# A change to a kernel

A Trainium2 kernel in raw Bass for eight cores. Each change is traced through the code before it is run; then its result is given, and at the end why.

## The inputs

From the reference program:

~~~python
D_MODEL = 1024
BATCH = 8
SEQ = 8192
DEPTH = 1
DEC_BATCH = 16
DEC_SEQ = 4096
PAST_LEN = 128
GRID_W = 64
N_MEM = 256
F_GROUPS = 4
F_GROUP_DIM = 96
F_WIDTH = F_GROUPS * F_GROUP_DIM
NA_HEADS = 6
NA_HEAD_DIM = 64
NA_WIDTH = NA_HEADS * NA_HEAD_DIM
CA_HEADS = 4
CA_HEAD_DIM = 64
CA_WIDTH = CA_HEADS * CA_HEAD_DIM
NA_KH_MAX = 8
NA_KW = 16
NA_QBLK = 16
NA_KBLK = 32
N_BRANCH = 3
IN_SPLITS = (F_WIDTH, F_WIDTH, 3 * NA_WIDTH, NA_WIDTH, CA_WIDTH, CA_WIDTH, N_BRANCH * D_MODEL)
IN_WIDTH = F_WIDTH * 2 + NA_WIDTH * 4 + CA_WIDTH * 2 + N_BRANCH * D_MODEL
EPS = 1e-6
NEG = -1e30
kernel_name = "hybrid_fnet_natten_memory_encoder"
def setup_inputs(seed: int = 0) -> dict:
    key = jax.random.key(seed)
    ks = jax.random.split(key, 16)
    f32 = jnp.float32
    nrm = lambda k, shape, s: jax.random.normal(k, shape, f32) * s
    return {
        "x_prompt": nrm(ks[0], (BATCH, SEQ, D_MODEL), 1.0),
        "x_sample": nrm(ks[1], (DEC_BATCH, DEC_SEQ, D_MODEL), 1.0),
        "mem_prompt": nrm(ks[2], (BATCH, N_MEM, D_MODEL), 1.0),
        "mem_sample": nrm(ks[3], (DEC_BATCH, N_MEM, D_MODEL), 1.0),
        "g_norm": 1.0 + nrm(ks[4], (DEPTH, D_MODEL), 0.02),
        "w_in": nrm(ks[5], (DEPTH, D_MODEL, IN_WIDTH), D_MODEL ** -0.5),
        "na_rpb": nrm(ks[6], (DEPTH, NA_HEADS, 2 * NA_KH_MAX - 1, 2 * NA_KW - 1), 0.1),
        "g_mem": 1.0 + nrm(ks[7], (DEPTH, D_MODEL), 0.02),
        "w_mem_kv": nrm(ks[8], (DEPTH, D_MODEL, 2 * CA_WIDTH), D_MODEL ** -0.5),
        "w_f_out": nrm(ks[9], (DEPTH, F_WIDTH, D_MODEL), F_WIDTH ** -0.5),
        "w_na_out": nrm(ks[10], (DEPTH, NA_WIDTH, D_MODEL), NA_WIDTH ** -0.5),
        "w_ca_out": nrm(ks[11], (DEPTH, CA_WIDTH, D_MODEL), CA_WIDTH ** -0.5),
        "w_out": nrm(ks[12], (DEPTH, D_MODEL, D_MODEL), D_MODEL ** -0.5),
        "g_final": 1.0 + nrm(ks[13], (D_MODEL,), 0.02),
    }
~~~

## The kernel

This version passes the check below. Parts that the changes do not touch are left out, as marked.

~~~python
import numpy as np
from contextlib import ExitStack
import concourse.bass as bass
import concourse.mybir as mybir
from concourse.bass_utils import run_bass_kernel_spmd
F32 = mybir.dt.float32
BF16 = mybir.dt.bfloat16
AF = mybir.ActivationFunctionType
ALU = mybir.AluOpType
D = 1024
EPS = 1e-6
NCORES = 8
GM_OFF = 2432
SLACK = 4.0
# ... lines 15 to 20 stand in the diff
    def __len__(self):
        return len(self.a)
    def push(self, x):
        a = self.a
        a.append(x)
        i = len(a) - 1
        while i > 0:
            p = (i - 1) >> 1
            if a[p] <= x:
# ... lines 30 to 52 left out
class Pool:
    def __init__(self, name, aps, psum=False, fifo=False):
        self.name = name
        self.aps = aps
        self.psum = psum
        self.fifo = fifo
        self.free = [(0.0, i) for i in range(len(aps))]
        self.prev = [[] for _ in aps]
        self.waiting = []
        self.nseq = 0
        self.nextseq = 0
        self.raw = set()
class Tile:
    __slots__ = ('pool', 'buf', 'seq', 'w', 'r', 'users', 'left', 'fin', 'free_t', 'prev', 'ap', 'sem', 'want')
    def __init__(self, pool=None, ap=None, sem=None):
        self.pool = pool
        self.ap = ap
        self.buf = None
        self.w = []
        self.r = []
        self.users = []
        self.left = 0
        self.fin = 0.0
        self.free_t = 0.0
        self.prev = []
        self.sem = sem
        self.seq = 0
        self.want = None
        if pool is not None:
            self.seq = pool.nseq
            pool.nseq += 1
    @property
    def a(self):
        return self.ap if self.pool is None else self.pool.aps[self.buf]
class Unit:
# ... lines 88 to 94 stand in the diff
        self.es = es
        self.psem = {e: es.enter_context(nc.semaphore('prog_' + e)) for e in ['pe', 'act', 'dve', 'pool']}
        self.dsem = {}
        self.units = []
        self.hint = 0.0
    def hop(self, a, b):
        if a.sem is not None:
            return 0.1
        if a.eng == b.eng:
            return 0.0 if a.eng == 'pe' else 0.07
        return 0.27 if a.eng == 'pe' else 0.14
    def op(self, eng, fns, cost, reads=(), writes=(), adds=(), alloc=(), after=(), dma=None, nbytes=0, hint=None, mode=0):
        u = Unit()
        u.mode = mode
        uid = len(self.units)
        deps = set(after)
        for t in reads:
            deps.update(t.w)
            if t.pool is not None and t.pool.psum:
                deps.update(t.r)
        for t in writes:
            deps.update(t.w)
            deps.update(t.r)
        deps.discard(uid)
        tiles = []
        for t in list(reads) + list(writes) + list(adds) + list(alloc):
            if t not in tiles:
                tiles.append(t)
        for t in reads:
            t.r.append(uid)
        for t in writes:
            t.w = [uid]
            t.r = []
        for t in adds:
            t.w.append(uid)
        for t in tiles:
            t.users.append(uid)
        u.eng = eng
        u.fns = fns if isinstance(fns, list) else [fns]
        u.deps = deps
        u.cost = cost
        u.sem = dma
        u.nbytes = nbytes
        u.hint = self.hint if hint is None else hint
        u.tiles = tiles
        u.writes = list(writes) + list(adds)
        u.users = []
        u.fin = None
        u.done = False
        self.units.append(u)
        return uid
    def dma(self, eng, out, in_, nbytes, sem, reads=(), writes=(), adds=(), after=(), hint=None):
        fn = lambda e, out=out, in_=in_: e.dma_start(out=out(), in_=in_())
        return self.op(eng, fn, 0.0, reads=reads, writes=writes, adds=adds, after=after, dma=sem, nbytes=nbytes, hint=hint)
# ... lines 149 to 159 left out
    def _order(self):
# ... lines 161 to 169 left out
        for i in range(n - 1, -1, -1):
# ... lines 171 to 176 left out
            if u.sem is not None:
# ... lines 178 to 191 left out
        while left:
# ... lines 193 to 221 left out
            late = 0.0
# ... lines 223 to 225 left out
            for t in need:
# ... lines 227 to 237 left out
                if t in u.writes and f[0] > late:
                    late = f[0]
# ... lines 240 to 242 left out
            for t in u.writes:
                if t.pool is not None and t.buf is not None and t.free_t > late:
                    late = t.free_t
# ... lines 246 to 259 left out
            if u.sem is not None:
# ... lines 261 to 303 left out
    def emit(self):
# ... lines 305 to 308 left out
        for u in U:
            if u.sem is not None:
                name, t = u.sem
                u.sem = name if t is None else '%s_%d' % (name, t.buf)
                if u.sem not in self.dsem:
                    self.dsem[u.sem] = self.es.enter_context(nc.semaphore('d_' + u.sem))
# ... lines 315 to 317 left out
        for e in self.ENG:
            for i in order[e]:
                u = U[i]
                if u.sem is not None:
# ... lines 322 to 327 left out
        for e in self.ENG:
            L = lists[e]
            wd = {}
            for i in order[e]:
# ... lines 332 to 342 left out
                for k, v in need.items():
# ... lines 344 to 347 left out
                    L.append(lambda en, sem=sem, v=v: en.wait_ge(sem, v))
                for fn in u.fns[:-1]:
                    L.append(fn)
                if u.sem is not None:
                    sem = self.dsem[u.sem]
                    L.append(lambda en, fn=u.fns[-1], sem=sem: fn(en).then_inc(sem, 16))
                else:
                    sem = self.psem[e]
                    L.append(lambda en, fn=u.fns[-1], sem=sem: fn(en).then_inc(sem, 1))
            for k, v in list(cnt.items()) + list(dcnt.items()):
                if v > 0 and wd.get(k, 0) < v:
                    wd[k] = v
                    sem = self.psem[k] if k in self.psem else self.dsem[k]
                    L.append(lambda en, sem=sem, v=v: en.wait_ge(sem, v))
# ... lines 362 to 382 left out
def c_act(n):
    return 0.172 + n / 1200.0
def c_dve(n, per=1.0):
    return 0.155 + n / (960.0 * per)
def c_mm(n):
    return max(n, 62) / 2400.0 + 0.0025
# ... lines 389 to 392 left out
def _consts():
# ... lines 394 to 398 left out
    for kind, L, nb in (('p', 128, 1), ('s', 64, 2)):
        H = L // 2 + 1
        N = 64 * L
        r = np.arange(L)
        sc = 1.0 / np.sqrt(96.0 * N)
# ... lines 404 to 449 left out
def build_nc():
    nc = bass.Bass("TRN2", target_bir_lowering=False)
    dt_in = lambda name, shape: nc.dram_tensor(name, list(shape), F32, kind="ExternalInput").ap()
    xp = dt_in("xp", [8192, D])
    xs = dt_in("xs", [2, 4096, D])
    mem = dt_in("mem", [3, 256, D])
# ... lines 456 to 458 left out
    w_1 = dt_in("w_1", [128, 8 * 384])
    w_a = dt_in("w_a", [128, 8 * 2432])
    w_b = dt_in("w_b", [128, 8 * 3072])
    w_kv = dt_in("w_kv", [128, 8 * 512])
    w_y = dt_in("w_y", [128, 8 * D])
    w_o = dt_in("w_o", [128, 8 * D])
    cst = {k: dt_in("c_" + k, v.shape) for k, v in _consts().items()}
    ebd = dt_in("eb", [128, 6 * 14 * 64])
    yp = nc.dram_tensor("yp", [8192, D], F32, kind="ExternalOutput").ap()
    ys = nc.dram_tensor("ys", [2, 4096, D], F32, kind="ExternalOutput").ap()
    yT = nc.dram_tensor("yT", [385, 16384], BF16).ap()
    kmd = nc.dram_tensor("kmd", [3, 128, 512], BF16).ap()
    vmd = nc.dram_tensor("vmd", [3, 128, 520], BF16).ap()
    with ExitStack() as es:
        T = Trk(nc, es)
        def at(name, off, shape, dt):
            return nc.alloc_sbuf_tensor_at(name, list(shape), dt, offset=BASE + off)
        places = []
        def size(shape, dt):
            return int(np.prod(shape[1:])) * (2 if dt == BF16 else 4)
        def static(name, off, shape, dt):
            places.append((name, off, size(shape, dt)))
            return Tile(ap=at(name, off, shape, dt)[:], sem=name)
        def pool(name, offs, shape, dt, **k):
            for o in offs:
                places.append((name, o, size(shape, dt)))
            return Pool(name, [at('%s_%d' % (name, i), o, shape, dt)[:] for i, o in enumerate(offs)], **k)
        pair_t = [es.enter_context(nc.psum_tensor("pp%d" % i, [128, 1024], F32)) for i in range(2)]
        banks = [p[:, i * 512:(i + 1) * 512] for p in pair_t for i in range(2)]
        banks += [es.enter_context(nc.psum_tensor("ps%d" % i, [128, 512], F32))[:] for i in range(4)]
        PS = Pool('ps', banks, psum=True)
# ... lines 490 to 504 stand in the diff
            o = sm[0]
            sm[0] += (nbytes + 31) // 32 * 32
            return static(name, o, shape, dt)
        ident = small('ident', 256, [128, 128], BF16)
        gn_t = small('gn_t', 32, [128, 8], F32)
        gmm_t = small('gmm_t', 32, [128, 8], F32)
# ... lines 511 to 516 stand in the diff
        o = o_Y
        Wf1 = static('Wf1', o, [128, 8, 384], BF16); o += 6144
        cs96 = static('cs96', o, [96, 98], BF16); o += 224
        WFT = pool('WfT', [o, o + 1024], [96, 4, 128], BF16); o += 2048
        Wkv = static('Wkv', o, [128, 8, 512], BF16); o += 8192
        MT = pool('memT', [o, o + 4096], [128, 8, 256], BF16); o += 8192
# ... lines 523 to 534 stand in the diff
            return 'act' if cp_ctr[0] % 2 else 'dve'
        def uids_of(*names):
            out = []
            for i, u in enumerate(T.units):
                for t in u.tiles:
                    if (t.pool is not None and t.pool.name in names) or (t.pool is None and t.sem in names):
                        out.append(i)
                        break
            return out
        known = {}
        def users_at(off, n):
            key = (frozenset(x[0] for x in places if x[1] < off + n and off < x[1] + x[2]), len(T.units))
# ... lines 547 to 549 left out
        def later(name, off, shape, dt):
            return Tile(pool2(name, [off], shape, dt))
        def pool2(name, offs, shape, dt, **k):
            used = [users_at(o, size(shape, dt)) for o in offs]
            p = pool(name, offs, shape, dt, **k)
            for i in range(len(offs)):
                T.occupy(p, i, used[i])
            return p
        def load_cast(X1, parts, src, pre):
            spans, o = [], 0
            for tl, ap, w, sc, sct in parts:
                spans.append((o, o + w, tl, ap, sc, sct))
                o += w
            for p0 in range(0, o, 2048):
                p1 = min(o, p0 + 2048)
                pre()
                s = Tile(X1)
                T.dma('sp', lambda s=s, p0=p0, p1=p1: s.a[:, 16:16 + p1 - p0], lambda p0=p0, p1=p1: src[:, p0:p1], (p1 - p0) * 512, (X1.name, s), writes=[s])
                for a0, a1, tl, ap, sc, sct in spans:
                    c0, c1 = max(a0, p0), min(a1, p1)
# ... lines 570 to 578 stand in the diff
            for i in range(len(p.aps)):
                t0 = Tile(p)
                t0.want = i
                p.raw.add(i)
                T.op('pool', lambda e, t0=t0: fn(e, t0), 0.3, writes=[t0], hint=hint)
        def transpose_h(xn, hT, eng, dst_ap=None, adds=()):
            b = bank()
            bv = lambda: b.a.bitcast(BF16).rearrange("p (k t) -> p k t", k=8)
            T.op('pe', [lambda e, k=k: e.transpose(out=bv()[:, k, :], in_=xn.a[:, k * 128:(k + 1) * 128], identity=ident.a) for k in range(8)],
                 8 * c_mm(128), reads=[xn, ident], writes=[b], alloc=[hT])
            dst = (lambda: hT.a) if dst_ap is None else dst_ap
            if eng == 'act':
                T.op('act', lambda e: e.activation(out=dst(), in_=bv(), func=AF.Copy), c_act(1024), reads=[b], adds=[hT])
            else:
                T.op('dve', lambda e: e.tensor_copy(out=dst(), in_=bv()), c_dve(1024, 2.0), reads=[b], adds=[hT])
        def transpose_dma(dst, dst_ap, src, src_ap, nbytes, sem):
            T.op('sp', lambda e: e.dma_start_transpose(out=dst_ap(), in_=src_ap()), 0.0, reads=[src], writes=[dst], dma=(sem, dst), nbytes=2 * nbytes)
        T.hint = -100.0
        T.op('dve', lambda e: e.memset(mh.a, -0.5), 0.1, writes=[mh])
        T.dma('sp', lambda: gn_t.a, lambda: gn[:, :], 4096, ('gn', None), writes=[gn_t])
# ... lines 599 to 607 stand in the diff
            bv = lambda b=b: b.a.bitcast(BF16).rearrange("p (k t) -> p k t", k=8)
            T.op('pe', [lambda e, k=k, g=g, bv=bv: e.transpose(out=bv()[0:96, g, :], in_=Wf1.a[:, k, g * 96:(g + 1) * 96], identity=ident.a) for g in range(4)],
                 4 * c_mm(128), reads=[Wf1, ident], writes=[b], alloc=[wt])
            copy_op(alt(), lambda wt=wt: wt.a, lambda bv=bv: bv()[0:96, 0:4, :], 512, [b], writes=[wt])
            b2 = bank()
            T.op('pe', [lambda e, g=g, wt=wt, b2=b2: e.matmul(b2.a[:, g * 98:(g + 1) * 98], lhsT=wt.a[:, g, :], rhs=cs96.a, start=True, stop=True) for g in range(4)],
                 4 * c_mm(98), reads=[wt, cs96], writes=[b2])
            copy_op(alt(), lambda k=k: Wp.a[:, k, :].rearrange("p (ri g j) -> p g ri j", ri=2, g=4), lambda b2=b2: b2.a[:, 0:392].rearrange("p (g ri j) -> p g ri j", g=4, ri=2), 392, [b2], adds=[Wp])
        T.dma('sp', lambda: sgn.a, lambda: cst['sgn'][:, :], 512, ('sgn', None), writes=[sgn], hint=20.0)
        T.dma('sp', lambda: gmm_t.a, lambda: gmm[:, :], 4096, ('gmm', None), writes=[gmm_t], hint=20.0)
        for k in ('p', 's'):
            T.dma('sp', lambda k=k: f1[k].a.bitcast(F32), lambda k=k: cst['f1_' + k][:, :], 32768, ('f1' + k, None), writes=[f1[k]], hint=60.0)
        def load_R(pool_, kind, hint):
            n = KINDS[kind]['H'] * 128
            R = Tile(pool_)
            T.dma('sp', lambda: R.a[:, 0, 0:n].bitcast(F32), lambda: cst['r_' + kind][:, :], n * 256, ('R' + kind, None), adds=[R], hint=hint)
            T.op('dve', lambda e: e.tensor_scalar(out=R.a[:, 1, 0:n], in0=R.a[:, 0, 0:n], scalar1=sgn.a[:, 0:1], scalar2=None, op0=ALU.mult), c_dve(n, 4.0), reads=[R, sgn], adds=[R], hint=hint)
            return R
# ... lines 626 to 636 stand in the diff
            vt = Tile(VMT)
            for hp in range(2):
                b = bank()
                T.op('pe', [lambda e, k=k, hp=hp, b=b: e.matmul(b.a[:, 0:256], lhsT=Wkv.a[:, k, hp * 128:(hp + 1) * 128], rhs=mt.a[:, k, :], start=(k == 0), stop=(k == 7)) for k in range(8)],
                     8 * c_mm(256), reads=[mt, Wkv], writes=[b], alloc=[kt])
                copy_op('act', lambda hp=hp: kt.a[:, hp, :], lambda b=b: b.a[:, 0:256], 256, [b], adds=[kt])
            T.op('pool', lambda e: e.memset(vt.a[:, :, :, 64:65], 1.0), 0.3, adds=[vt])
            for ck in range(2):
                b = bank()
                T.op('pe', [lambda e, k=k, ck=ck, b=b: e.matmul(b.a[:, 0:256], lhsT=mt.a[:, k, ck * 128:(ck + 1) * 128], rhs=Wkv.a[:, k, 256:512], start=(k == 0), stop=(k == 7)) for k in range(8)],
                     8 * c_mm(256), reads=[mt, Wkv], writes=[b], alloc=[vt])
                copy_op('dve', lambda ck=ck: vt.a[:, ck, :, 0:64], lambda b=b: b.a[:, 0:256].rearrange("p (h d) -> p h d", h=4), 256, [b], adds=[vt])
            T.dma('sp', lambda: kmd[mi], lambda: kt.a.rearrange("p a b -> p (a b)"), 131072, ('kmd%d' % mi, None), reads=[kt], writes=[kmdt[mi]])
            T.dma('sp', lambda: vmd[mi], lambda: vt.a.rearrange("p a b c -> p (a b c)"), 133120, ('vmd%d' % mi, None), reads=[vt], writes=[vmdt[mi]])
        kmdt = [Tile() for _ in range(3)]
        vmdt = [Tile() for _ in range(3)]
        xp_c = xp.rearrange("(r c) d -> r (c d)", c=64)
# ... lines 654 to 687 stand in the diff
            col0 = 0 if kind == 'p' else 8192
            Gs = []
            T.hint = base
            for q in range(2):
# ... lines 692 to 707 stand in the diff
                        for i in range(nk):
                            k1 = k0 + i
                            both = 0 < k1 < H - 1
                            rv = lambda s, k1=k1: R.a[:, :, (k1 * 2 + s) * 64:(k1 * 2 + s) * 64 + 64]
                            fns.append(lambda e, i=i, k1=k1, b=b, G=G, bb=bb, both=both, rv=rv: e.matmul(b.a[0:98, i * 128:(i + 1) * 128].rearrange("p (d k) -> p d k", d=2), lhsT=G.a[:, bb * L + k1, :], rhs=rv(0), start=True, stop=not both))
# ... lines 713 to 745 stand in the diff
        gf_t = later('gf_t', o_R + 29184, [128, D], F32)
        n = 6 * 14 * 64
# ... lines 748 to 761 stand in the diff
        WinB = [later('WinB%d' % k, o_G + 512 + 6144 * k if k < 4 else o_G + 25088 + 6144 * (k - 4), [128, 3072], BF16) for k in range(8)]
        Wo = later('Wo', o_Y + 16384, [128, 8, D], BF16)
        Wf = later('Wf', o_Y, [128, 3, D], BF16)
        Wn = later('Wn', o_Y + 6144, [128, 3, D], BF16)
        Wc = later('Wc', o_Y + 12288, [128, 2, D], BF16)
        t_W = t_F2 + 30
        T.hint = t_W
        wh = [t_W]
        def step():
            wh[0] += 1.0
# ... lines 772 to 779 stand in the diff
        XE = pool2('xe', [o_XN + 32], [128, D + 1], F32)
        XN = pool2('xn', [o_XN + 4160], [128, D + 1], BF16)
        HT = pool2('hT', [o_XN + 6240 + 2048 * i for i in range(4)], [128, 8, 128], BF16)
        YB = pool2('ybuf', [o_XN + 14432 + 768 * i for i in range(2)], [128, 384], BF16)
        PC = pool2('Pc', [o_XN + 15968], [128, D], BF16)
        QT = pool2('qT', [o_XN + 18016, o_D + 49664, o_R + 15552], [128, 384], BF16)
        P4 = pool2('Pn', [o_R + 1536 * i for i in range(6)], [128, 6, 128], BF16, fifo=True)
        P5 = pool2('P5', [o_R + 9216], [128, 6, 128], BF16)
        VR = pool2('Vr', [o_R + 10752 + 800 * i for i in range(6)], [128, 6, 65], BF16)
        FT = pool2('FT', [o_X + 20544 + 2048 * i for i in range(2)], [128, 3, 128], BF16)
        NT = pool2('NT', [o_X + 21312 + 2048 * i for i in range(2)], [128, 3, 128], BF16)
        CT = pool2('CT', [o_X + 22080 + 2048 * i for i in range(2)], [128, 2, 128], BF16)
        XL = pool2('xl', [o_X + 4128 * i for i in range(2)], [128, D + 1], F32)
        T2 = pool2('th2', [o_X + 8256 + 2048 * i for i in range(4)], [128, 512], F32)
        MG = pool2('mrg', [o_X + 16448], [128, D], BF16)
        MTP = pool2('mT', [o_X + 18496], [128, D], BF16)
        KM = pool2('KmT', [o_KM], [128, 2, 256], BF16)
        VM = pool2('Vm', [o_KM + 1024], [128, 2, 4, 65], BF16)
        init(VR, lambda e, t: e.memset(t.a[:, :, 64:65], 1.0), t_W)
        init(P5, lambda e, t: e.memset(t.a, 0.0), t_W)
# ... lines 800 to 807 left out
        def run_seq(xa, ya, yc0, nt, mi, g0):
# ... lines 809 to 813 left out
            H, K, V = {}, {}, {}
            def front(t):
                x = Tile(XE)
                T.dma('sp', lambda: x.a[:, 0:D], lambda: xa[t * 128:(t + 1) * 128, :], 524288, ('xe', x), writes=[x])
                xn = Tile(XN)
                h = H[t] = Tile(HT)
                ss = rms(x, lambda: x.a, xn, alloc=[h])
# ... lines 821 to 842 left out
            def tile(t):
# ... lines 844 to 855 left out
                for tau in taus:
# ... lines 857 to 863 left out
                    for hp in range(3):
                        for par in range(2):
                            bb = (b0, b1)[par]
                            fns.append(lambda e, hp=hp, par=par, bb=bb, kt=kt, m=m, qo=qo, n1=n1: e.matmul(bb.a[0:m, hp * n1:(hp + 1) * n1], lhsT=kt.a[64 * par:64 * par + 64, hp, 0:m], rhs=q.a[64 * par:64 * par + 64, hp * 128 + qo:hp * 128 + qo + n1], start=True, stop=True))
                    T.op('pe', fns, 6 * 0.0275, reads=[kt, q], writes=[b0, b1], alloc=[P], mode=1)
                    for par in range(2):
                        bb = (b0, b1)[par]
# ... lines 871 to 882 left out
                nk = len(taus)
# ... lines 884 to 898 left out
                for hp in range(2):
                    for ck in range(2):
                        for par in range(2):
                            bb = (b0, b1)[par]
                            fns.append(lambda e, hp=hp, ck=ck, par=par, bb=bb: e.matmul(bb.a[:, (hp * 2 + ck) * 128:(hp * 2 + ck + 1) * 128], lhsT=km.a[64 * par:64 * par + 64, hp, ck * 128:(ck + 1) * 128], rhs=qc.a[64 * par:64 * par + 64, hp * 128:(hp + 1) * 128], start=True, stop=True))
                T.op('pe', fns, 8 * 0.0275, reads=[km, qc], writes=[b0, b1], alloc=[pc], mode=1)
                for par in range(2):
                    bb = (b0, b1)[par]
# ... lines 907 to 924 left out
                xl = Tile(XL)
                T.dma('sp', lambda: xl.a[:, 0:D], lambda: xa[t * 128:(t + 1) * 128, :], 524288, ('xl', xl), writes=[xl])
                mrg = Tile(MG)
                for half in range(2):
                    acc = None
                    for bi, (act_, W_, nkc) in enumerate(((f_, Wf, 3), (n_, Wn, 3), (c_, Wc, 2))):
                        col = bi * 1024 + half * 512
                        t2 = Tile(T2)
                        bg = bank()
                        ug = T.op('pe', mm8(bg, 512, h, col, W=WinB), 8 * c_mm(512), reads=[h] + WinB, writes=[bg], alloc=[t2])
                        T.op('act', lambda e, t2=t2, bg=bg: e.activation(out=t2.a, in_=bg.a, func=AF.Tanh, scale=0.5), c_act(512), reads=[bg], writes=[t2])
                        by = bank()
                        T.op('pe', [lambda e, kc=kc, by=by, act_=act_, W_=W_, half=half, nkc=nkc: e.matmul(by.a, lhsT=act_.a[:, kc, :], rhs=W_.a[:, kc, half * 512:(half + 1) * 512], start=(kc == 0), stop=(kc == nkc - 1)) for kc in range(nkc)],
                             nkc * c_mm(512), reads=[act_, W_], writes=[by], after=[ug])
                        T.op('dve', lambda e, t2=t2, by=by: e.scalar_tensor_tensor(out=t2.a, in0=t2.a, scalar=1.0, in1=by.a, op0=ALU.add, op1=ALU.mult), c_dve(512), reads=[t2, by], writes=[t2])
                        if bi == 0:
                            acc = t2
                        elif bi == 1:
                            T.op('dve', lambda e, t2=t2, acc=acc: e.tensor_tensor(out=acc.a, in0=acc.a, in1=t2.a, op=ALU.add), c_dve(512), reads=[acc, t2], writes=[acc])
                        else:
                            T.op('dve', lambda e, t2=t2, acc=acc, half=half: e.tensor_tensor(out=mrg.a[:, half * 512:(half + 1) * 512], in0=acc.a, in1=t2.a, op=ALU.add), c_dve(512), reads=[acc, t2], adds=[mrg])
                mt = Tile(MTP)
                transpose_dma(mt, lambda: mt.a.rearrange("p (k t) -> p k t", k=8), mrg, lambda: mrg.a, 262144, 'mT')
                for half in range(2):
# ... lines 949 to 955 stand in the diff
                T.dma('pool', lambda: ya[t * 128:(t + 1) * 128, :], lambda: xl.a[:, 0:D], 524288, ('out', xl), reads=[xl])
            for t in range(nt + 3):
                if t < nt:
                    T.hint = t_B + (g0 + t + 1) * T0
                    front(t)
                if t >= 3:
                    T.hint = t_B + (g0 + t - 2) * T0
                    tile(t - 3)
        run_seq(xp, yp, 0, 64, 0, 0)
# ... lines 965 to 1002 left out
~~~

## The check

Each version is built for the chip and then run in the instruction-level simulator with its race detector on. The run must end, and the outputs must be finite and agree with the reference within bounds. A version can fail by a data race, a semaphore race, a deadlock, NaN or inf, wrong values, a read of memory that it has not written, or a refusal by the build. The simulator fills memory that was never written with NaN and refuses most reads of bytes that still belong to an earlier tile.

## Change 1, to the kernel above

~~~diff
--- before.py
+++ after.py
@@ -15,6 +15,8 @@
 OFF = dict(gf=0, q=384, k=768, v=1152, gna=1536, qca=1920, gca=2176)
 BASE = 16512
 EPSCOL = 32.0 * EPS ** 0.5
+EPS_HI = 0.03173828125
+EPS_LO = (EPSCOL ** 2 - EPS_HI ** 2) ** 0.5
 class Heap:
     def __init__(self):
         self.a = []
@@ -88,7 +90,7 @@
     __slots__ = ('eng', 'fns', 'deps', 'cost', 'sem', 'hint', 'tiles', 'writes', 'nbytes', 'users', 'ndep', 'ready', 'fin', 'done', 'dl', 'mode')
 class Trk:
     ENG = ['pe', 'act', 'dve', 'pool', 'sp']
-    DMA_RATE = 340e3
+    DMA_RATE = 315e3
     DMA_LAT = 2.2
     def __init__(self, nc, es):
         self.nc = nc
@@ -490,15 +492,18 @@
         PAIR = Pool('pair', [p[:] for p in pair_t], psum=True)
         bank = lambda: Tile(PS)
         o_D, o_G, o_X, o_XN, o_HT, o_WP, o_Y, o_R, o_SM = 0, 50176, 100352, 125216, 129312, 137760, 144032, 176800, 210080
-        D_pool = pool('Dsp', [o_D], [128, 196, 2, 64], BF16)
-        G_pool = [pool('G%d' % q, [o_G + q * 25088], [128, 128, 98], BF16) for q in range(2)]
+        D_all = at('D_all', o_D, [128, 196, 2, 64], BF16)[:]
+        D_pool = [Pool('Dsp%d' % q, [D_all[:, 98 * q:98 * q + 98]]) for q in range(2)]
+        places += [('Dsp%d' % q, o_D + 25088 * q, 25088) for q in range(2)]
+        G_pool = [pool('G0', [o_G], [128, 128, 98], BF16), None]
+        MX = pool('mx', [o_G + 25088 + 8288 * i for i in range(3)], [128, 2072], F32)
         Y_pool = pool('Yst', [o_Y], [128, 2, 8192], BF16)
         R_pool = pool('R', [o_R], [128, 2, 65 * 2 * 64], BF16)
-        x_at = [o_X + 8288 * i for i in range(3)] + [o_G + 25088 + 8288 * i for i in range(3)]
-        X1 = pool('x1', x_at, [128, 2072], F32)
-        XN1 = pool('xn1', [o_XN + 2048 * i for i in range(2)], [128, D], BF16)
-        HT1 = pool('h1T', [o_HT + 2048 * i for i in range(3)], [128, 8, 128], BF16)
-        junk = static('junk', o_HT + 6144, [128, D + 1], BF16)
+        x_at = [o_X + 4160 * i for i in range(6)]
+        X1 = pool('x1', x_at, [128, 2066], BF16)
+        XN1 = pool('xn1', [o_XN + 96 + 2048 * i for i in range(2)], [128, D], BF16)
+        HT1 = pool('h1T', [o_HT + 96 + 2048 * i for i in range(3)], [128, 8, 128], BF16)
+        junk = static('junk', o_HT + 6240, [128, D + 2], BF16)
         Wp = static('Wp', o_WP, [128, 8, 392], BF16)
         sm = [o_SM]
         def small(name, nbytes, shape, dt):
@@ -511,6 +516,7 @@
         sgn = small('sgn', 4, [128, 1], F32)
         mh = small('mh', 4, [128, 1], F32)
         SS = Pool('ss', [small('ss%d' % i, 4, [128, 1], F32).ap for i in range(4)])
+        S2 = Pool('ss2', [static('s2%d' % i, o_HT + 8320 + 32 * i, [128, 2], F32).ap for i in range(4)])
         RD = Pool('rden', [small('rd%d' % i, 24, [128, 6], F32).ap for i in range(4)])
         o_KM = sm[0]
         f1 = {k: static('f1_' + k, o_KM + 256 * i, [128, 128], BF16) for i, k in enumerate(('p', 's'))}
@@ -523,12 +529,12 @@
         KMT = pool('kmt', [o, o + 1024], [128, 2, 256], BF16); o += 2048
         VMT = pool('vmt', [o, o + 1056], [128, 2, 4, 65], BF16); o += 2112
         cp_ctr = [0]
-        def copy_op(eng, out, in_, n, reads, writes=(), adds=(), per=1.0, hint=None, scale=None):
+        def copy_op(eng, out, in_, n, reads, writes=(), adds=(), per=1.0, hint=None, scale=None, slow=1.0):
             if eng == 'act':
                 sc = 1.0 if scale is None else scale
-                return T.op('act', lambda e: e.activation(out=out(), in_=in_(), func=AF.Copy, scale=sc), c_act(n), reads=reads, writes=writes, adds=adds, hint=hint)
+                return T.op('act', lambda e: e.activation(out=out(), in_=in_(), func=AF.Copy, scale=sc), slow * c_act(n), reads=reads, writes=writes, adds=adds, hint=hint)
             if scale is None:
-                return T.op('dve', lambda e: e.tensor_copy(out=out(), in_=in_()), c_dve(n, per), reads=reads, writes=writes, adds=adds, hint=hint)
+                return T.op('dve', lambda e: e.tensor_copy(out=out(), in_=in_()), slow * c_dve(n, per), reads=reads, writes=writes, adds=adds, hint=hint)
             return T.op('dve', lambda e: e.tensor_scalar(out=out(), in0=in_(), scalar1=scale, scalar2=None, op0=ALU.mult), c_dve(n, per), reads=reads, writes=writes, adds=adds, hint=hint)
         def alt():
             cp_ctr[0] += 1
@@ -570,9 +576,9 @@
                     if c0 < c1:
                         copy_op(alt(), lambda ap=ap, c0=c0, c1=c1, a0=a0: ap()[:, c0 - a0:c1 - a0], lambda s=s, c0=c0, c1=c1, p0=p0: s.a[:, 16 + c0 - p0:16 + c1 - p0], c1 - c0,
                                 [s] + ([sct] if sct is not None else []), adds=[tl], per=2.0, scale=sc)
-        def rms(x, xv, jk, alloc=()):
+        def rms(x, xv, jk, alloc=(), n=None):
             ss = Tile(SS)
-            T.op('act', lambda e: e.activation(out=jk.a, in_=xv(), func=AF.Square, scale=1.0 / 32, accum_out=ss.a), c_act(1024) + 0.2, reads=[x], writes=[jk, ss], alloc=alloc)
+            T.op('act', lambda e: e.activation(out=jk.a if n is None else jk.a[:, 0:n], in_=xv(), func=AF.Square, scale=1.0 / 32, accum_out=ss.a), c_act(1024) + 0.2, reads=[x], writes=[jk, ss], alloc=alloc)
             T.op('pool', lambda e: e.tensor_tensor(out=ss.a, in0=ss.a, in1=mh.a, op=ALU.pow), 0.62, reads=[ss, mh], writes=[ss])
             return ss
         def init(p, fn, hint=None):
@@ -599,9 +605,10 @@
         T.dma('sp', lambda: ident.a.bitcast(F32), lambda: cst['ident'][:, :], 32768, ('ident', None), writes=[ident])
         T.dma('sp', lambda: cs96.a.bitcast(F32), lambda: cst['cs96'][:, :], 18816, ('cs96', None), writes=[cs96])
         def eps_cols(p, hint):
-            init(p, lambda e, t: [e.memset(t.a[:, 0:16], EPSCOL), e.memset(t.a[:, 2064:2072], EPSCOL)][1], hint)
-        eps_cols(X1, -100.0)
-        load_cast(X1, [(Wf1, lambda k=k: Wf1.a[:, k, :], 384, gn_t.a[:, k:k + 1], gn_t) for k in range(8)], w_1, lambda: None)
+            init(p, lambda e, t: [e.memset(t.a[:, o:o + 1], v) for o, v in ((14, EPS_HI), (15, EPS_LO), (2064, EPS_HI), (2065, EPS_LO))][3], hint)
+        init(MX, lambda e, t: [e.memset(t.a[:, 0:16], EPSCOL), e.memset(t.a[:, 2064:2072], EPSCOL)][1])
+        eps_cols(X1, -90.0)
+        load_cast(MX, [(Wf1, lambda k=k: Wf1.a[:, k, :], 384, gn_t.a[:, k:k + 1], gn_t) for k in range(8)], w_1, lambda: None)
         for k in range(8):
             b = bank()
             wt = Tile(WFT)
@@ -626,11 +633,11 @@
         def memory(mi, hint):
             T.hint = hint
             mt = Tile(MT)
-            x = Tile(X1)
-            T.dma('sp', lambda: x.a[:, 16:2064], lambda: mem[mi].rearrange("(p two) d -> p (two d)", two=2), 1048576, ('x1', x), writes=[x])
+            x = Tile(MX)
+            T.dma('sp', lambda: x.a[:, 16:2064], lambda: mem[mi].rearrange("(p two) d -> p (two d)", two=2), 1048576, ('mx', x), writes=[x])
             for i in range(2):
                 xn = Tile(XN1)
-                ss = rms(x, lambda i=i: x.a[:, 15 + 1025 * i:1040 + 1025 * i], junk)
+                ss = rms(x, lambda i=i: x.a[:, 15 + 1025 * i:1040 + 1025 * i], junk, n=D + 1)
                 T.op('dve', lambda e, xn=xn, ss=ss, i=i: e.tensor_scalar(out=xn.a, in0=x.a[:, 16 + D * i:16 + D * i + D], scalar1=ss.a, scalar2=None, op0=ALU.mult), c_dve(1024, 1.7), reads=[x, ss], writes=[xn])
                 transpose_h(xn, mt, 'dve', dst_ap=lambda i=i: mt.a[:, :, i * 128:(i + 1) * 128])
             kt = Tile(KMT)
@@ -654,34 +661,30 @@
         xs_c = xs.rearrange("b (r c) d -> (b r) (c d)", c=64)
         TA = 1.85
         def stage_A(kind, base, X1):
-            Dt = Tile(D_pool)
+            Dt = [Tile(D_pool[q]) for q in range(2)]
             src = xp_c if kind == 'p' else xs_c
             for c in range(64):
                 T.hint = base + (c + 1) * TA
                 half = c % 2
                 if half == 0:
-                    x = Tile(X1)
-                    T.dma('sp', lambda x=x: x.a[:, 16:2064], lambda c=c: src[:, c * D:(c + 2) * D], 1048576, (X1.name, x), writes=[x])
-                xn = Tile(XN1)
-                ss = rms(x, lambda x=x, half=half: x.a[:, 15 + 1025 * half:1040 + 1025 * half], junk)
-                T.op('dve', lambda e, x=x, xn=xn, ss=ss, half=half: e.tensor_scalar(out=xn.a, in0=x.a[:, 16 + D * half:16 + D * half + D], scalar1=ss.a, scalar2=None, op0=ALU.mult), c_dve(1024, 1.7), reads=[x, ss], writes=[xn])
+                    x, ss, pp = Tile(X1), Tile(S2), Tile(PAIR)
+                    T.dma('pool', lambda x=x: x.a[:, 16:2064], lambda c=c: src[:, c * D:(c + 2) * D], 1048576, (X1.name, x), writes=[x])
+                T.op('act', lambda e, x=x, ss=ss, half=half: e.activation(out=junk.a, in_=x.a[:, 14 + 1026 * half:1040 + 1026 * half], func=AF.Square, scale=1.0 / 32, accum_out=ss.a[:, half:half + 1]), c_act(1024) + 0.2, reads=[x], writes=[junk], adds=[ss])
                 h = Tile(HT1)
-                transpose_h(xn, h, 'dve')
-                if half == 0:
-                    pp = Tile(PAIR)
+                bt = bank()
+                bv = lambda bt=bt: bt.a.bitcast(BF16).rearrange("p (k t) -> p k t", k=8)
+                T.op('pe', [lambda e, k=k, x=x, bv=bv, half=half: e.transpose(out=bv()[:, k, :], in_=x.a[:, 16 + D * half + k * 128:16 + D * half + (k + 1) * 128], identity=ident.a) for k in range(8)],
+                     8 * c_mm(128), reads=[x, ident], writes=[bt], alloc=[h])
+                T.op('dve', lambda e, h=h, bv=bv: e.tensor_copy(out=h.a, in_=bv()), 0.69, reads=[bt], writes=[h])
                 T.op('pe', [lambda e, k=k, h=h, pp=pp, half=half: e.matmul(pp.a[:, half * 512:half * 512 + 392], lhsT=h.a[:, k, :], rhs=Wp.a[:, k, :], start=(k == 0), stop=(k == 7)) for k in range(8)],
-                     8 * c_mm(392), reads=[h, Wp], adds=[pp])
+                     8 * c_mm(392), reads=[h, Wp], adds=[pp], alloc=Dt)
                 if half == 1:
-                    eng = 'dve' if (c // 2) % 3 == 0 else 'act'
-                    dst = lambda c=c: Dt.a.rearrange("p j ri c -> p ri j c")[:, :, :, c - 1:c + 1]
-                    srcp = lambda pp=pp: pp.a.rearrange("p (c x) -> p c x", c=2)[:, :, 0:392].rearrange("p c (ri j) -> p ri j c", ri=2)
-                    if eng == 'act':
-                        T.op('act', lambda e, dst=dst, srcp=srcp: e.activation(out=dst(), in_=srcp(), func=AF.Copy), 0.86, reads=[pp], adds=[Dt])
-                    else:
-                        T.op('dve', lambda e, dst=dst, srcp=srcp: e.tensor_copy(out=dst(), in_=srcp()), 0.98, reads=[pp], adds=[Dt])
+                    T.op('pool', lambda e, ss=ss: e.tensor_tensor(out=ss.a, in0=ss.a, in1=mh.a.broadcast_to([128, 2]), op=ALU.pow), 0.75, reads=[mh, ss], writes=[ss])
+                    T.op('dve', lambda e, c=c, pp=pp, ss=ss: e.tensor_tensor(out=D_all.rearrange("p j ri c -> p ri j c")[:, :, :, c - 1:c + 1], in0=pp.a.rearrange("p (c x) -> p c x", c=2)[:, :, 0:392].rearrange("p c (ri j) -> p ri j c", ri=2),
+                                                                            in1=ss.a.unsqueeze(1).unsqueeze(1).broadcast_to([128, 2, 196, 2]), op=ALU.mult), 0.98, reads=[pp, ss], adds=Dt)
             return Dt
         ydt = {'p': Tile(), 's': Tile()}
-        def stage_F(kind, Dt, R, base):
+        def stage_F(kind, Dt, R, base, late, spread):
             L, H = KINDS[kind]['L'], KINDS[kind]['H']
             nb = 128 // L
             S = 64 * L
@@ -692,16 +695,20 @@
                 G = Tile(G_pool[q])
                 Gs.append(G)
                 for c0 in range(0, 98, 4):
+                    T.hint += 0.4
                     nch = min(4, 98 - c0)
                     b = bank()
-                    T.op('pe', [lambda e, i=i, c0=c0, q=q, b=b: e.matmul(b.a[:, i * 128:(i + 1) * 128], lhsT=Dt.a[:, q * 98 + c0 + i, :, :].rearrange("p ri c -> p (ri c)"), rhs=f1[kind].a, start=True, stop=True) for i in range(nch)],
-                         nch * c_mm(128), reads=[Dt, f1[kind]], writes=[b], alloc=[G])
+                    T.op('pe', [lambda e, i=i, c0=c0, q=q, b=b: e.matmul(b.a[:, i * 128:(i + 1) * 128], lhsT=Dt[q].a[:, c0 + i, :, :].rearrange("p ri c -> p (ri c)"), rhs=f1[kind].a, start=True, stop=True) for i in range(nch)],
+                         nch * c_mm(128), reads=[Dt[q], f1[kind]], writes=[b], alloc=[G])
                     copy_op(alt(), lambda G=G, c0=c0, nch=nch: G.a[:, :, c0:c0 + nch], lambda b=b, nch=nch: b.a[:, 0:nch * 128].rearrange("p (c k) -> p k c", c=nch), nch * 128, [b], adds=[G])
             for q in range(2):
                 G = Gs[q]
-                Y = Tile(Y_pool)
+                Y = Tile(Y_pool) if nb == 1 else None
                 for bb in range(nb):
+                    if nb == 2:
+                        Y = Tile(YS)
                     for k0 in range(0, H, 4):
+                        T.hint = late + spread * (q + (bb + k0 / H) / nb)
                         nk = min(4, H - k0)
                         b = bank()
                         fns = []
@@ -713,33 +720,36 @@
                             if both:
                                 fns.append(lambda e, i=i, k1=k1, b=b, G=G, bb=bb, rv=rv: e.matmul(b.a[0:98, i * 128:(i + 1) * 128].rearrange("p (d k) -> p d k", d=2), lhsT=G.a[:, bb * L + H + k1 - 1, :], rhs=rv(1), start=False, stop=True))
                         T.op('pe', fns, len(fns) * c_mm(128), reads=[G, R], writes=[b], alloc=[Y])
-                        yv = lambda Y=Y, bb=bb: Y.a[0:98, :, bb * S:(bb + 1) * S].rearrange("p d (k2 k1) -> p d k2 k1", k1=L)
-                        copy_op(alt(), lambda yv=yv, k0=k0, nk=nk: yv()[:, :, :, k0:k0 + nk], lambda b=b, nk=nk: b.a[0:98, 0:nk * 128].rearrange("p (k d q) -> p d q k", k=nk, d=2), nk * 128, [b], adds=[Y])
+                        yv = lambda Y=Y, bb=bb: Y.a[0:98, :, :].rearrange("p d (k2 k1) -> p d k2 k1", k1=L)
+                        copy_op(alt(), lambda yv=yv, k0=k0, nk=nk: yv()[:, :, :, k0:k0 + nk], lambda b=b, nk=nk: b.a[0:98, 0:nk * 128].rearrange("p (k d q) -> p d q k", k=nk, d=2), nk * 128, [b], adds=[Y], slow=1.3)
                         a0, a1 = max(k0, 1), min(k0 + nk, H - 1)
                         if a1 > a0:
                             stop = L - a1
-                            copy_op(alt(), lambda yv=yv, a0=a0, stop=stop: yv()[:, ::-1, ::-1, L - a0:stop:-1], lambda b=b, nk=nk, a0=a0, a1=a1, k0=k0: b.a[0:98, 0:nk * 128].rearrange("p (k d q) -> p d q k", k=nk, d=2)[:, :, :, a0 - k0:a1 - k0], (a1 - a0) * 128, [b], adds=[Y])
-                T.dma('sp', lambda q=q: yT[q * 98:(q + 1) * 98, col0:col0 + 8192], lambda Y=Y: Y.a[0:98, 0, :], 98 * 16384, ('yTd', None), reads=[Y], adds=[ydt[kind]])
-                for gi in range(2):
-                    r0 = 196 + (2 * q + gi) * 47
-                    T.dma('sp', lambda r0=r0: yT[r0:r0 + 48, col0:col0 + 8192], lambda Y=Y, gi=gi: Y.a[1 + 49 * gi:49 + 49 * gi, 1, :], 48 * 16384, ('yTm%d' % gi, None), reads=[Y], writes=[ydt[kind]])
+                            copy_op(alt(), lambda yv=yv, a0=a0, stop=stop: yv()[:, ::-1, ::-1, L - a0:stop:-1], lambda b=b, nk=nk, a0=a0, a1=a1, k0=k0: b.a[0:98, 0:nk * 128].rearrange("p (k d q) -> p d q k", k=nk, d=2)[:, :, :, a0 - k0:a1 - k0], (a1 - a0) * 128, [b], adds=[Y], slow=1.3)
+                    c0 = col0 + bb * S
+                    T.dma('sp', lambda q=q, c0=c0: yT[q * 98:(q + 1) * 98, c0:c0 + S], lambda Y=Y: Y.a[0:98, 0, :], 98 * S * 2, ('yTd', None), reads=[Y], adds=[ydt[kind]])
+                    for gi in range(2):
+                        r0 = 196 + (2 * q + gi) * 47
+                        T.dma('sp', lambda r0=r0, c0=c0: yT[r0:r0 + 48, c0:c0 + S], lambda Y=Y, gi=gi: Y.a[1 + 49 * gi:49 + 49 * gi, 1, :], 48 * S * 2, ('yTm%d' % gi, None), reads=[Y], writes=[ydt[kind]])
         t_F = 64 * TA + 25.0
         Rp = load_R(R_pool, 'p', t_F - 20)
         Dp = stage_A('p', 15.0, X1)
-        T.hint = 120.0
-        load_cast(X1, [(Wkv, lambda k=k: Wkv.a[:, k, :], 512, gmm_t.a[:, k:k + 1], gmm_t) for k in range(8)], w_kv, lambda: None)
+        T.hint = 70.0
+        load_cast(MX, [(Wkv, lambda k=k: Wkv.a[:, k, :], 512, gmm_t.a[:, k:k + 1], gmm_t) for k in range(8)], w_kv, lambda: None)
         for mi in range(3):
-            memory(mi, 130.0 + 12 * mi)
+            memory(mi, 85.0 + 14 * mi)
         early = [Wf1, cs96, Wkv]
         pools0 = {}
+        G_pool[1] = pool2('G1', [o_G + 25088], [128, 128, 98], BF16)
         T.occupy(Y_pool, 0, uids_of('Wf1', 'cs96', 'Wkv', 'WfT', 'memT', 'kmt', 'vmt'))
-        stage_F('p', Dp, Rp, t_F + 45)
+        stage_F('p', Dp, Rp, t_F + 10, t_F + 60, 40)
         RS_pool = pool('Rs', [o_R], [128, 2, 33 * 2 * 64], BF16)
         T.occupy(RS_pool, 0, uids_of('R'))
         Rs = load_R(RS_pool, 's', t_F + 100)
-        X2 = pool2('x2', x_at, [128, 2072], F32)
+        X2 = pool2('x2', x_at, [128, 2066], BF16)
+        MX2 = pool2('mx2', [o_G + 25088 + 8288 * i for i in range(3)], [128, 2072], F32)
         eps_cols(X2, t_F)
-        Ds = stage_A('s', t_F + 15, X2)
+        Ds = stage_A('s', t_F + 5, X2)
         t_F2 = t_F + 15 + 64 * TA
         Tful = later('Tful', o_R + 16896, [128, 6, 14, 64], BF16)
         Tm2 = later('Tm2', o_R + 27648, [128, 6, 2, 64], BF16)
@@ -748,14 +758,15 @@
         T.hint = t_F + 130
         T.dma('sp', lambda: gf_t.a, lambda: gfin[:, :], 524288, ('gf', None), writes=[gf_t])
         for o in range(0, n, 1792):
-            s = Tile(X2)
-            T.dma('sp', lambda s=s: s.a[:, 16:1808], lambda o=o: ebd[:, o:o + 1792], 917504, ('x2', s), writes=[s])
+            s = Tile(MX2)
+            T.dma('sp', lambda s=s: s.a[:, 16:1808], lambda o=o: ebd[:, o:o + 1792], 917504, ('mx2', s), writes=[s])
             T.op('act', lambda e, s=s, o=o: e.activation(out=Tful.a.rearrange("p h j q -> p (h j q)")[:, o:o + 1792], in_=s.a[:, 16:1808], func=AF.Exp), c_act(1792), reads=[s], adds=[Tful])
         T.op('dve', lambda e: e.tensor_copy(out=Tm2.a, in_=Tful.a[:, :, 10:12, :]), c_dve(768, 2.0), reads=[Tful], writes=[Tm2])
         T.op('dve', lambda e: e.memset(Tm2.a[0:64, :, 1, :], 0.0), 0.4, writes=[Tm2])
         STG = pool2('stg', [o_X + 8288 * i for i in range(3)], [128, 2072], F32)
         G_pool[1] = pool2('G1s', [o_G + 25088], [128, 128, 98], BF16)
-        stage_F('s', Ds, Rs, t_F2 + 45)
+        YS = pool2('YS', [o_Y, o_Y + 16384], [128, 2, 4096], BF16)
+        stage_F('s', Ds, Rs, t_F2 - 40, t_F2 - 0, 5.0)
         for i in range(4):
             T.occupy(PS, i, uids_of('pair'))
         WinA = [later('WinA%d' % k, o_D + 4864 * k, [128, 2432], BF16) for k in range(8)]
@@ -772,8 +783,11 @@
             T.hint = wh[0]
         load_cast(STG, [(WinA[k], lambda k=k: WinA[k].a, 2432, gn_t.a[:, k:k + 1], gn_t) for k in range(8)], w_a, step)
         load_cast(STG, [(WinB[k], lambda k=k: WinB[k].a, 3072, gn_t.a[:, k:k + 1], gn_t) for k in range(8)], w_b, step)
-        load_cast(STG, [(t, lambda t=t, k=k: t.a[:, k, :], D, 0.5, None) for t, n in ((Wf, 3), (Wn, 3), (Wc, 2)) for k in range(n)], w_y, step)
-        load_cast(STG, [(Wo, lambda k=k: Wo.a[:, k, :], D, 0.5, None) for k in range(8)], w_o, step)
+        for W, wd, o, n in ((Wf, w_y, 0, 3), (Wn, w_y, 3, 3), (Wc, w_y, 6, 2), (Wo, w_o, 0, 8)):
+            for k in range(0, n, 2):
+                step()
+                m = min(2, n - k)
+                T.dma('pool', lambda W=W, k=k, m=m: W.a[:, k:k + m, :].rearrange("p k d -> p (k d)"), lambda wd=wd, o=o, k=k, m=m: wd[:, (o + k) * D:(o + k + m) * D], m * 524288, (W.pool.name, None), adds=[W])
         KT = pool2('kT', [o_D + 38912 + 768 * i for i in range(6)], [128, 3, 128], BF16)
         TH = pool2('th', [o_D + 43520 + 1536 * i for i in range(3)], [128, 384], F32)
         AB = pool2('act_b', [o_D + 48128 + 768 * i for i in range(2)], [128, 384], BF16)
@@ -949,7 +963,7 @@
                     ob = bank()
                     T.op('pe', [lambda e, k=k, half=half, ob=ob: e.matmul(ob.a, lhsT=mt.a[:, k * 128:(k + 1) * 128], rhs=Wo.a[:, k, half * 512:(half + 1) * 512], start=(k == 0), stop=(k == 7)) for k in range(8)],
                          8 * c_mm(512), reads=[mt, Wo], writes=[ob])
-                    T.op('dve', lambda e, half=half, ob=ob: e.tensor_tensor(out=xl.a[:, half * 512:(half + 1) * 512], in0=xl.a[:, half * 512:(half + 1) * 512], in1=ob.a, op=ALU.add), c_dve(512), reads=[xl, ob], writes=[xl])
+                    T.op('dve', lambda e, half=half, ob=ob: e.scalar_tensor_tensor(out=xl.a[:, half * 512:(half + 1) * 512], in0=ob.a, scalar=0.25, in1=xl.a[:, half * 512:(half + 1) * 512], op0=ALU.mult, op1=ALU.add), c_dve(512), reads=[xl, ob], writes=[xl])
                 jk = Tile(XN)
                 ss = rms(xl, lambda: xl.a, jk)
                 T.op('dve', lambda e: e.scalar_tensor_tensor(out=xl.a[:, 0:D], in0=xl.a[:, 0:D], scalar=ss.a, in1=gf_t.a, op0=ALU.mult, op1=ALU.mult), c_dve(1024) + 0.07, reads=[xl, ss, gf_t], writes=[xl])
~~~

### Trace

1. Hunks in order.
- `EPS_HI`, `EPS_LO`: two bf16 epsilon columns.
- `DMA_RATE` 315e3: cost model, so the schedule moves.
- Layout: `Dsp0`/`Dsp1` as halves of `D_all`, fp32 `MX` over the G1 bytes, `X1` as six bf16 slots, `XN1`/`HT1`/`junk` moved by 96 bytes.
- New pool `S2` ('ss2'), [128, 2] fp32.
- `copy_op` gains `slow`; `rms` gains `n`.
- `eps_cols` writes columns 14, 15, 2064, 2065; `MX` is initialised and stages `w_1`.
- `memory` stages through `MX`.
- `stage_A`: casting Pool DMA, transposes of raw x, scaling at PSUM evacuation.
- `stage_F`: `Dt[q]`, per-batch `YS` tiles, `yT` stores per batch on 'yTd', 'yTm0', 'yTm1'.
- Driver: `G1`, `X2`, `MX2`, `YS`, hints.
- `Wf`, `Wn`, `Wc`, `Wo` loaded by casting Pool DMAs, unscaled.
- Residual add uses `scalar=0.25`.

2. Do the new places collide? `X1` slots step 4160 and hold 4132 bytes; slot 5 ends at 100352+20800+4132 = 125284, and `XN1` starts at 125312. `XN1` ends at 129408, where `HT1` starts. `HT1` ends at 135552, where `junk` starts; its 2052 bytes end at 137604. `S2` covers 137632 to 137736, below `o_WP` = 137760. `MX` takes 24864 of G1's 25088 bytes. Each `Dsp` half is 98·128·2 = 25088 bytes. `YS` is 2·16384 = 32768 = `o_R − o_Y`. No two live places overlap.

3. Is every Square input written? Half 0 reads `14:1040`, half 1 reads `1040:2066`, each 1026 wide like `junk`. The DMA writes `16:2064` and `eps_cols` writes the other four columns, for `X1` and again for `X2`. The four memsets share one increment. The Trainium skill, GPSIMD Engine Reference, warns that Pool instructions are no barrier between cores, but the hazard it names is reading another core's partitions; each core here writes its own 16 partitions, instruction after instruction. `EPS_HI` = 130/4096 is exact in bf16, and (HI²+LO²)/1024 = 1e-6. `memory` reads `15:1040` and `1040:2065` of `MX`, covered by memsets `0:16` and `2064:2072`, into `junk[:, 0:1025]`. `MX2` has no init, but only its loaded `16:1808` is read.

4. Are the operands legal? The Trainium skill, DMA: Bandwidth & Descriptors, assigns casting DMAs to GpSimd, and both new casting loads use `'pool'`. The transposes read bf16 SBUF and write aligned 128-element runs into one bank. The multiply has one PSUM input (`pp`) and three free dims. The pow touches SBUF only. The residual op has one PSUM input, `ob`.

5. Do the values hold? At c=0 and c=1 the Squares fill `ss[:,0]` and `ss[:,1]`; the pow `reads=[mh, ss]` depends on both adds. The multiply writes `[:, :, :, 0:2]`, with `ss` broadcast so that its column is the last axis c. At c=33 the slice is 32:34, at c=63 it is 62:64. A per-token factor commutes with the projection by `Wp`. `Dt[q].a[:, c0+i]` is row 98q+c0+i of `D_all`, the old index. Two factors of 0.5 leave the weights and 0.25 returns at the add. `w_y` offsets: Wf 0 and 2, Wn 3 and 5, Wc 6, ending at 8·D. `yv` spans 64·128 = 8192 for 'p' and 64·64 = 4096 for 's'; `c0` is 8192 then 12288.

6. Are the overlays handed over? `G1` is created after `memory`, so it collects the 'mx' users. `MX2` follows `stage_F('p')` and collects 'G1'; `G1s` follows the `ebd` loop and collects 'mx2'. `YS` collects 'Yst'; `Wf` to `Wo` collect 'YS'; `WinA` matches the pool names 'Dsp0' and 'Dsp1'. Every wait points at earlier units. `bt` is freed by a copy whose `h` is allocated at the transposes, so `stage_A('s')` stalled on `alloc=Dt` does not starve `stage_F('p')` of banks. No cycle appears.

7. Does `S2` escape `users_at`? Its places are named 's20' to 's23', but its tiles belong to pool 'ss2', so `uids_of` finds none. `HT` slot 3, 137600 to 139648, covers those bytes. It also overlaps `junk` and `Wp`, so it waits for all Squares and the last `Wp` matmul, but not for the last pow or the last multiply. `front` first loads `XE`, which overlaps 'x2' and 'h1T' and so starts after the c=63 matmul; a 2.2 latency, a Square and a pow follow. The last multiply is ready as soon as that matmul and its pow finish, well ahead of them. The lines that write `xn` and `h` are left out, so the ordering is likely but not shown.

8. Can two stores share 'yTd' in flight? Previously one `Y` slot kept the q=1 store behind all three q=0 stores. Now `YS` has two slots, and the 'yTd' store uses `adds=[ydt[kind]]`, with no dependency on the earlier one. Kind 'p' leaves 32; the 's' stores raise it to 48, 64, 80, 96. The first 'yTm0' store waits on SP for 48. If SP issues the bb=1 store before that wait, its increments can meet it, the case the Trainium skill, DMA: Bandwidth & Descriptors, warns of. By the cost model the first store takes 802816/315e3 + 2.2 = 4.7. The bb=1 tile needs nine matmul groups and 17 copies at about 0.78 (ACT) and 0.89 (DVE), near 7, and its hints lie after those of bb=0. So SP passes the wait at 4.7 and issues the next store at 7. Slot 0 frees near 11.5, its store issues near 18.5, after the wait for 64 near 11.7. The fourth store issues near 25.5, after the wait for 80 near 23.2. The margin is about 2.3, and queued `STG` loads could consume it; `_order` and the wait building in `emit` are left out.

9. Other semaphores. 'yTm0' and 'yTm1' stores use `writes=`, so they chain, which also orders the overlapping rows (step 47, count 48), and the last one covers every 'yTd' store for readers. 'Wo' gets four DMAs and 'Wf', 'Wn' two each; `reads=[mt, Wo]` and `reads=[act_, W_]` depend on all adds, so the wait is the full 64 or 32. 'x1', 'x2', 'mx', 'mx2' are per slot. Ten semaphores are added.

10. Weighing. No fault is certain on every schedule. The shared 'yTd' semaphore ranks first among possible faults, followed by the `S2` bytes under `HT` slot 3. The riskiest new access is the bb=1 'yTd' store; it is closed when the `writes=[ydt[kind]]` store's wait precedes it on SP, which the costs favour. The forecast is a pass, with a semaphore race as the main alternative.

Verdict before the run: it passes the check (chance of passing: 60 in 100).

### Result

The version failed with a semaphore race.

~~~text
SemaphoreRace: SP (I-63232) waits for semaphore $127 d_yTd >= 48, which can be met by SP (I-63222) (incremented it to 48) and also by SP (I-63225) (incremented it to 64): on hardware the wait may pass after either.
~~~

## Trying a fix

Step 8 found this: `d_yTd >= 48` counts the first 's' store, I-63222. The other `YS` slot's store, I-63225, raises the count to 64 before SP's wait I-63232, unordered. A repair can separate the slots' counts; `('yTd', Y)` does, keeping both slots.

~~~diff
--- before.py
+++ after.py
@@ -728,5 +728,5 @@
                             copy_op(alt(), lambda yv=yv, a0=a0, stop=stop: yv()[:, ::-1, ::-1, L - a0:stop:-1], lambda b=b, nk=nk, a0=a0, a1=a1, k0=k0: b.a[0:98, 0:nk * 128].rearrange("p (k d q) -> p d q k", k=nk, d=2)[:, :, :, a0 - k0:a1 - k0], (a1 - a0) * 128, [b], adds=[Y], slow=1.3)
                     c0 = col0 + bb * S
-                    T.dma('sp', lambda q=q, c0=c0: yT[q * 98:(q + 1) * 98, c0:c0 + S], lambda Y=Y: Y.a[0:98, 0, :], 98 * S * 2, ('yTd', None), reads=[Y], adds=[ydt[kind]])
+                    T.dma('sp', lambda q=q, c0=c0: yT[q * 98:(q + 1) * 98, c0:c0 + S], lambda Y=Y: Y.a[0:98, 0, :], 98 * S * 2, ('yTd', Y), reads=[Y], adds=[ydt[kind]])
                     for gi in range(2):
                         r0 = 196 + (2 * q + gi) * 47
~~~

Each slot refill waits for that slot's earlier stores, so successive increments of `d_yTd_0` or `d_yTd_1` are ordered. 'yTm0' and 'yTm1' already chain through `writes=[ydt[kind]]`. The patch needs one more semaphore and no space. The `S2` bytes under `HT` slot 3 remain the main hidden risk; a scaling on DVE after the last multiply likely orders them. Unseen numerical faults weigh less, so a pass is favoured. Chance of passing: 80 in 100.

The patched version passed the check.

The pass confirms that separate counts for the two `YS` slots end the reported race; the patched version was not run on a chip. The patch cures the fault and gives up no overlap. "Each slot refill waits for that slot's earlier stores" rests on left-out lines, so it is likely rather than shown. The pass shows no reported conflict on the `S2` bytes under `HT` slot 3.

## Why change 1 failed

The rule that decides the case is settled from the tools' source: between DMAs, an increment that a wait for at least a count did not count is safe only when it is ordered after that wait or after the increments that the wait counted. Here neither held, because the `'yTd'` store has `adds=[ydt[kind]]` and `op` builds no dependency from `adds`. Before the change the single `Y_pool` slot likely held the next store behind all three stores of the previous tile.

The Trainium skill, DMA: Bandwidth & Descriptors, says a shared count can pass early on the chip; 98 rows use 14 engines, so the second issue posts 2 at once. Harm is unsettled: this wait separates disjoint rows (0 to 97, 196 to 243), and the same page orders a completion after that engine's earlier writes, which the 48-row stores on 16 engines likely cover.

The trace in hindsight. Step 8 named the semaphore, the value 48 and the missing dependency, then closed on timing: "So SP passes the wait at 4.7 and issues the next store at 7." It assumed that the bb=0 store issues at once and that the bb=1 copies start only afterwards; no printed line enforces either. "Its hints lie after those of bb=0" was never counted: with `spread` 5.0 and `nb` 2 the two stores' hints differ by 2.5, less than the 4.7 of the first store. Step 10 accepted "which the costs favour" as a closing line.

Step 7 is wrong that `XE` overlaps 'h1T': it ends at 129348 and `HT1` starts at 129408; it overlaps 'x2' and 'xn1', so that step's "starts after the c=63 matmul" does not follow. The bytes of the second suspicion, `S2` under `HT` slot 3, stand unchanged in the patched version, where the simulator reported nothing.

To carry over. When a DMA's source pool gains a second slot, check whether its semaphore is named per slot or per store. If two DMAs on one name have no dependency between them and a wait counts only one of them, treat the wait as raced unless a printed line, not a cost estimate, puts it, or the counted DMA's completion, before the second issue.
